# One transformer layer: two gated feed-forward blocks around a 16-head attention mixer

A Trainium2 kernel in raw Bass, and a series of changes to it. Each change is traced through the code, then its result is given.

SP streams weight pieces into three `raw` slots; ScalarE copies each half to `whi`, VectorE writes the remainder to `wlo`, and four half slots feed the matmuls. PE accumulates blocks alternately in `acc[0]` and `acc[1]`; ScalarE's `copy_main` and VectorE's `add_halves` join the two column halves of each block. In the mixer, the slot of head H projects q, k and v while earlier heads are normalised, scored, passed through a softmax and multiplied with their values; a tail finishes the last heads among the first output-projection blocks. Order between engines, and mostly also between two instructions of one engine, comes from counting semaphores such as `weights_used`, `block_summed` and `mix_ready`. `Count` turns a head or block index into the semaphore value to wait for.

## The inputs

The reference program's inputs, by name, type and shape:

~~~text
x: float32 [1, 256, 2048]
ffn1_norm: float32 [1, 2048]
ffn1_w_in: float32 [1, 2048, 11008]
ffn1_w_out: float32 [1, 5504, 2048]
mix_norm: float32 [1, 2048]
w_in: float32 [1, 2048, 6152]
q_norm_a: float32 [1, 128]
k_norm_a: float32 [1, 128]
q_norm_b: float32 [1, 128]
k_norm_b: float32 [1, 128]
forget_bias: float32 [1, 8]
rel_bias_table: float32 [32, 8]
w_out: float32 [1, 2048, 2048]
ffn2_norm: float32 [1, 2048]
ffn2_w_in: float32 [1, 2048, 11008]
ffn2_w_out: float32 [1, 5504, 2048]
~~~

## The kernel

This version passes the check below. Parts that the changes do not touch are left out, as marked.

~~~python
import math
from contextlib import ExitStack
import numpy as np
import concourse.bass as bass
from concourse import mybir
P = 128
D_MODEL, SEQ, HEAD_DIM = 2048, 256, 128
D_FF = ((8 * D_MODEL // 3 + 127) // 128) * 128
KT = D_MODEL // P
FT = D_FF // P
TB = SEQ // P
H_A = H_B = 8
N_HEADS = H_A + H_B
D_A = H_A * HEAD_DIM
EPS = 1e-6
SCALE = HEAD_DIM ** -0.5
MASKED = -1e30
NUM_BUCKETS, MAX_DISTANCE = 32, 2048
PATTERNS = ((128, 1), (512, 4), (2048, 16))
VEC = 384
HALF = KT // 2
OUT_TILES = [min(KT, FT - KT * t) for t in range(3)]
RAW_SLOTS, HALF_SLOTS = 3, 4
UNROLL = 6
FFN_IN = [0, 0]
FFN_OUT = [0, 0]
FFN_OUT[0] = 2 * FT
HEADS = FFN_OUT[0] + 3 * KT
W_OUT = HEADS + 3 * N_HEADS
FFN_IN[1] = W_OUT + KT
FFN_OUT[1] = FFN_IN[1] + 2 * FT
END = FFN_OUT[1] + 3 * KT
B_FFN_IN, B_FFN_OUT = [0, 0], [0, 0]
B_FFN_OUT[0] = 2 * FT
B_HEADS = B_FFN_OUT[0] + KT
B_W_OUT = B_HEADS + 3 * N_HEADS
B_FFN_IN[1] = B_W_OUT + KT
B_FFN_OUT[1] = B_FFN_IN[1] + 2 * FT
class Count:
    def __init__(self, off, reg=None, step=0):
        self.off, self.reg, self.step = off, reg, step
    def __add__(self, k):
        return Count(self.off + k, self.reg, self.step)
    def __sub__(self, k):
        return self + (-k)
    def __mul__(self, k):
        return Count(self.off * k, self.reg, self.step * k)
    def __floordiv__(self, k):
        assert self.step % k == 0
        return Count(self.off // k, self.reg, self.step // k)
    def __mod__(self, k):
        assert self.step % k == 0
        return self.off % k
    def exists(self):
        return self.off >= 0
    def value(self):
        return self.off if self.reg is None or not self.step else self.reg * self.step + self.off
def wait(eng, sem, count):
    if isinstance(count, int):
        count = Count(count)
    assert count.reg is None or count.off >= 0
    if count.reg is None and count.off <= 0:
        return
    eng.wait_ge(sem, count.value())
def cols(index, size):
    return bass.ds((index * size).value(), size)
def layer(nc, io, out):
    f32, f32r = mybir.dt.float32, mybir.dt.float32r
    ALU, ACT, AX = mybir.AluOpType, mybir.ActivationFunctionType, mybir.AxisListType
    ctx = ExitStack()
    with ctx:
        base = -(-nc.sbuf_base // 64) * 64
        place = [base]
        def sb(name, shape, dtype=f32):
            size = -(-int(np.prod(shape[1:])) * 4 // 32) * 32
            t = nc.alloc_sbuf_tensor_at(name, shape, dtype, offset=place[0])
            place[0] += size
            return t
# ... lines 79 to 83 left out
        wlo = sb("wlo", [P, HALF_SLOTS, HALF, P], f32r)
        main = sb("main", [P, 2, SEQ])
        total = sb("total", [P, 2, SEQ])
        xsq = sb("xsq", [P, 2, SEQ])
        ssq = sb("ssq", [P, SEQ])
        rstd = sb("rstd", [P, SEQ])
        gate_at = place[0]
        gate, silu, up, act_f = (sb(n, [P, SEQ]) for n in ("gate", "silu", "up", "act_f"))
        ident = sb("ident", [P, P])
        gain_rows = sb("gain_rows", [KT, P])
        gain_rows2 = sb("gain_rows2", [2 * KT + 4, P])
        gains = sb("gains", [P, 64])
        gqk = sb("gqk", [P, 2])
        inv_d = sb("inv_d", [P, 1])
        inv_h = sb("inv_h", [P, 1])
        inv_hr = sb("inv_hr", [P, 1], f32r)
        neg_half = sb("neg_half", [P, TB])
        xss4 = sb("xss4", [P, TB, 4])
        xss = sb("xss", [P, TB])
        xms = sb("xms", [P, TB])
        xrs = sb("xrs", [P, TB])
        f_bias = sb("f_bias", [H_B, 1])
# ... lines 106 to 128 left out
        hsq = xsq
        hsq_hi, hsq_lo = (sb(n, [P, 2, 2 * SEQ], f32r) for n in ("hsq_hi", "hsq_lo"))
        prob, pnorm, probT = (sb(n, [P, 3 * P]) for n in ("prob", "pnorm", "probT"))
        f_main, f_tot, f_exp = (t[0:H_B, :] for t in (gate, silu, up))
        nlfT = sb("nlfT", [P, TB, H_B])
        ncum = sb("ncum", [P, TB, H_B])
        hms, hrs = (sb(n, [P, 2 * SEQ]) for n in ("hms", "hrs"))
        hcorr = nc.alloc_sbuf_tensor_at("hcorr", [P, 2 * SEQ], f32, offset=gate_at)
        mx, nmx, den, rden = (sb(n, [P, TB]) for n in ("mx", "nmx", "den", "rden"))
        ends.append(place[0])
        assert max(ends) <= nc.sbuf_usable_end, (ends, nc.sbuf_usable_end)
        place[0] = xs_at
        x_final = sb("x_final", [P, 2, SEQ])
        ost = sb("ost", [P, 2, TB, P])
        def ps(name):
            return ctx.enter_context(nc.psum_tensor(name, [P, 512], f32))
# ... lines 145 to 149 left out
        scratch = nc.dram_tensor("bias_vectors", (H_A, P, VEC), f32).ap()
        def sem(name):
            return ctx.enter_context(nc.semaphore(name))
# ... lines 153 to 171 left out
        f_psum, f_copied, f_step, f_exped, nlf_ready, nlfT_psum, nlfT_ready, ncum_psum, ncum_ready, row_psum, d_built = (
            sem(n) for n in ("f_psum", "f_copied", "f_step", "f_exped", "nlf_ready", "nlfT_psum", "nlfT_ready",
                             "ncum_psum", "ncum_ready", "row_psum", "d_built"))
        q_ready, k_ready, v_ready, inv_hr_ready = (
            sem(n) for n in ("q_ready", "k_ready", "v_ready", "inv_hr_ready"))
        squared, squared_hi, squared_ready = (sem(n) for n in ("squared", "squared_hi", "squared_ready"))
        hms_psum, hms_ready, hlog_ready, hrs_guessed, hcorr_step, hrs_ready, qn_ready, kn_ready = (
            sem(n) for n in ("hms_psum", "hms_ready", "hlog_ready", "hrs_guessed", "hcorr_step", "hrs_ready", "qn_ready", "kn_ready"))
        vN_psum, vN_ready, logit_psum, logit_ready, max_ready, nmax_ready, exp_ready = (
            sem(n) for n in ("vN_psum", "vN_ready", "logit_psum", "logit_ready", "max_ready", "nmax_ready", "exp_ready"))
        den_ready, rden_ready, prob_ready, probT_psum, probT_ready, o_psum, mix_hi, mix_ready = (
            sem(n) for n in ("den_ready", "rden_ready", "prob_ready", "probT_psum", "probT_ready", "o_psum", "mix_hi", "mix_ready"))
        ost_psum, ost_ready = sem("ost_psum"), sem("ost_ready")
        stored = [sem("stored0"), sem("stored1")]
        def x_tile(j):
            return xT[:, cols(j, SEQ)]
        def x_split(j, part):
            return xs[:, bass.ds(j.value(), 1), part, :].rearrange("p a s -> p (a s)")
        def d_tile(head, lo, hi):
            at = (head // 2 + (H_A if head % 2 else 0)) * (3 * P)
            return dmat[:, bass.ds((at + lo).value(), hi - lo)]
        def mix_tile(head, part):
            at = head // 2 + (H_A if head % 2 else 0)
            return mix[:, bass.ds(at.value(), 1), part, :].rearrange("p a s -> p (a s)")
# ... lines 196 to 200 left out
        def _(sp):
            def piece(n, src, tiles=KT):
                wait(sp, weights_lo, (n - RAW_SLOTS + 1) * 2)
                sp.dma_start(raw[:, n % RAW_SLOTS, 0:tiles, :], src).then_inc(raw_full[n % RAW_SLOTS], 16)
            sp.dma_start(gain_rows[:], io["ffn1_norm"][0].rearrange("(k p) -> k p", p=P)).then_inc(gains_loaded, 16)
            x_rows = io["x"][0].rearrange("(b p) d -> p b d", p=P)
            for c in range(4):
                w = D_MODEL // 4
                sp.dma_start(x_in[:, :, c * w:(c + 1) * w], x_rows[:, :, c * w:(c + 1) * w]).then_inc(x_loaded[c], 16)
            for u in range(2):
                w_in = io[f"ffn{u + 1}_w_in"][0].rearrange("(k p) f -> p k f", p=P)
                w_out = io[f"ffn{u + 1}_w_out"][0].rearrange("(t p) d -> p t d", p=P)
                def in_piece(q, n):
                    c = (q // 2) * P + (D_FF if q % 2 else 0)
                    piece(n, w_in[:, :, bass.ds(c.value(), P)])
                for q in range(2):
                    in_piece(Count(q), Count(FFN_IN[u] + q))
                with sp.Fori(0, (2 * FT - 2) // UNROLL) as i:
                    for q in range(2, 2 + UNROLL):
                        in_piece(Count(q, i, UNROLL), Count(FFN_IN[u] + q, i, UNROLL))
                with sp.Fori(0, KT // 2) as i:
                    for q in range(UNROLL):
                        j, t = Count(q // 3, i, 2), q % 3
                        piece(Count(FFN_OUT[u] + q, i, UNROLL),
                              w_out[:, KT * t:KT * t + OUT_TILES[t], cols(j, P)], OUT_TILES[t])
                if u == 0:
                    w_mix = io["w_in"][0].rearrange("(k p) f -> p k f", p=P)
                    with sp.Fori(0, N_HEADS // 2) as i:
                        for q in range(UNROLL):
                            c = Count((q // 3) * 3 * D_A + (q % 3) * D_A, i, HEAD_DIM)
                            piece(Count(HEADS + q, i, UNROLL), w_mix[:, :, bass.ds(c.value(), P)])
                    w_o = io["w_out"][0].rearrange("(k p) d -> p k d", p=P)
                    for j in range(4):
                        piece(Count(W_OUT + j), w_o[:, :, j * P:(j + 1) * P])
                    with sp.Fori(0, (KT - 4) // UNROLL) as i:
                        for q in range(UNROLL):
                            piece(Count(W_OUT + 4 + q, i, UNROLL), w_o[:, :, cols(Count(4 + q, i, UNROLL), P)])
        @block.gpsimd
        def _(pool):
            pool.memset(inv_d[:], 1.0 / D_MODEL).then_inc(small_set, 1)
            pool.memset(inv_h[:], 1.0 / HEAD_DIM).then_inc(small_set, 1)
            pool.memset(neg_half[:], -0.5).then_inc(small_set, 1)
            pool.memset(ident[:], 0.0).then_inc(ident_zero, 1)
            pool.wait_ge(ident_zero, 1)
            pool.affine_select(out=ident[:], in_=ident[:], compare_op=ALU.not_equal, fill=1.0, base=0,
                               pattern=[[-1, P]], channel_multiplier=1).then_inc(ident_ready, 1)
            pool.dma_start(table[:], io["rel_bias_table"]).then_inc(vec_loaded, 16)
            pool.dma_start(one_hot[:], io["c_one_hot"]).then_inc(vec_loaded, 16)
            pool.dma_start(vec_mask[:], io["c_vec_mask"]).then_inc(vec_loaded, 16)
            for s, name in enumerate(("mix_norm", "ffn2_norm")):
                pool.dma_start(gain_rows2[s * KT:(s + 1) * KT, :], io[name][0].rearrange("(k p) -> k p", p=P)).then_inc(gains2_loaded, 16)
            for s, name in enumerate(("q_norm_a", "k_norm_a", "q_norm_b", "k_norm_b")):
                pool.dma_start(gain_rows2[2 * KT + s:2 * KT + s + 1, :], io[name]).then_inc(gains2_loaded, 16)
            pool.dma_start(wf[:], io["w_in"][0].rearrange("(k p) f -> p k f", p=P)[:, :, 6 * D_A:6 * D_A + H_B]).then_inc(f_loaded, 16)
            pool.dma_start(f_bias[:], io["forget_bias"].rearrange("a h -> h a")).then_inc(f_loaded, 16)
            def add_square(X, j0):
                wait(pool, x_squared, X + 1)
                if j0:
                    wait(pool, xms_psum, X.off // KT)
                    pool.tensor_copy(ssq[:], xsq[:, X % 2, :]).then_inc(ssq_added, 1)
                else:
                    wait(pool, ssq_added, X)
                    pool.tensor_tensor(ssq[:], ssq[:], xsq[:, X % 2, :], ALU.add).then_inc(ssq_added, 1)
            def x_power(s):
                wait(pool, xms_ready, s + 1)
                pool.tensor_tensor(xrs[:], xms[:], neg_half[:], ALU.pow).then_inc(xrs_ready, 1)
            pool.wait_ge(small_set, 3)
            x_power(0)
            pool.wait_ge(vec_ready, 1)
            pool.dma_start(scratch, vec[:].rearrange("h (a v) -> h a v", a=1).to_broadcast([H_A, P, VEC])).then_inc(vec_stored, 16)
            for s in (1, 2):
                first = KT * (s - 1)
                add_square(Count(first), True)
                add_square(Count(first + 1), False)
                with pool.Fori(0, KT // 2 - 1) as i:
                    for j in range(2):
                        add_square(Count(first + 2 + j, i, 2), False)
                if s == 1:
                    pool.wait_ge(weights_used, 2 * HEADS)
                    pool.wait_ge(vec_stored, 16)
                    pool.dma_start(mult[:], io["c_mult"]).then_inc(mixer_loaded, 16)
                    pool.dma_start(causal[:], io["c_causal"]).then_inc(mixer_loaded, 16)
                    pool.dma_start(upper[:], io["c_upper"]).then_inc(mixer_loaded, 16)
                    d_a = dmat[:, 0:H_A * 3 * P].rearrange("p (h c) -> p h c", h=H_A)
                    for b in range(TB):
                        src = bass.AP(tensor=scratch.tensor, offset=SEQ - 1 - b * P,
                                      ap=[[VEC - 1, P], [P * VEC, H_A], [1, (b + 1) * P]])
                        pool.dma_start(d_a[:, :, b * P:b * P + (b + 1) * P], src).then_inc(mixer_loaded, 16)
                x_power(s)
        @block.tensor
        def _(pe):
            mm = nc.tensor.matmul
            def pair(bank, slot, kk, moving, first, last, m=P):
                mm(bank[:, 0:2 * SEQ], whi[:, slot, kk, :], moving.rearrange("p a s -> p (a s)"), start=first, stop=False,
                   skip_group_check=True)
                return mm(bank[:, SEQ:2 * SEQ], wlo[:, slot, kk, :], moving[:, 0, :], start=False, stop=last,
                          skip_group_check=True)
            def half(h, bank, tiles, k0, k_total, moving, before=None):
                wait(pe, weights_lo, h + 1)
                for kk in range(tiles):
# ... lines 301 to 303 left out
                    last = pair(bank, h % HALF_SLOTS, kk, moving[:, k, :, :], k == 0, k == k_total - 1)
                last.then_inc(weights_used, 1)
            def in_block(n, b, moving, before=None, between=None):
                wait(pe, block_summed, b - 1)
                half(n * 2, acc[b % 2], HALF, 0, KT, moving, before)
                if between:
                    between()
                half(n * 2 + 1, acc[b % 2], HALF, HALF, KT, moving, before)
            def out_block(n, b, before=None):
                wait(pe, block_summed, b - 1)
                for h in range(6):
                    half(n * 2 + h, acc[b % 2], half_tiles(h), HALF * h, FT, act, before)
            def x_stats(s):
                wait(pe, ssq_added, KT * s)
                for b in range(TB):
                    last = mm(ps_st[:, b:b + 1], ssq[:, b * P:(b + 1) * P], inv_d[:], start=True, stop=True)
                last.then_inc(xms_psum, 1)
            def x_spread(s):
                wait(pe, xrs_ready, s + 1)
                for b in range(TB):
                    last = mm(ps_bc[:, b * P:(b + 1) * P], xrs[:, b:b + 1].to_broadcast([P, P]), ident[:],
                              start=True, stop=True, skip_group_check=True)
                last.then_inc(rstd_psum, 1)
            pe.wait_ge(gains_loaded, 16)
            pe.wait_ge(ident_ready, 1)
            nc.tensor.transpose(ps_st[:, 0:KT], gain_rows[:], ident[0:KT, 0:KT]).then_inc(gains_psum, 1)
            for j in range(KT):
                if j % 4 == 0:
# ... lines 332 to 336 left out
            def small_products():
                pe.wait_ge(gains2_loaded, 6 * 16)
                pe.wait_ge(gains_ready, 1)
                rows = 2 * KT + 4
                nc.tensor.transpose(ps_st[:, 0:rows], gain_rows2[:], ident[0:rows, 0:rows]).then_inc(gains_psum, 1)
                pe.wait_ge(vec_loaded, 48)
                mm(ps_o[0:H_A, 0:VEC], table[:], one_hot[:], start=True, stop=True).then_inc(vec_psum, 1)
            def ffn_in(u, before, s):
                n, b = FFN_IN[u], B_FFN_IN[u]
                in_block(Count(n), Count(b), xs, before)
# ... lines 347 to 349 left out
                with pe.Fori(0, (2 * FT - 2) // UNROLL) as i:
                    for q in range(2, 2 + UNROLL):
                        in_block(Count(n + q, i, UNROLL), Count(b + q, i, UNROLL), xs)
            def tile_ready(first):
                return lambda k: wait(pe, x_ready, first + k + 1)
            small_products()
# ... lines 356 to 361 left out
            def head_stats(H):
                if not H.exists():
                    return
                wait(pe, squared_ready, H * 2 + 2)
                mm(ps_st[:], inv_hr[:].to_broadcast([P, P]), hsq_hi[:, H % 2, :], start=True, stop=False)
                mm(ps_st[:], inv_hr[:].to_broadcast([P, P]), hsq_lo[:, H % 2, :], start=False, stop=True).then_inc(hms_psum, 1)
            def v_turn(H):
                if not H.exists():
                    return
                wait(pe, v_ready, H + 1)
                wait(pe, vN_ready, H)
                for b in range(TB):
                    last = nc.tensor.transpose(ps_v[:, b * P:(b + 1) * P], vT[:, b * P:(b + 1) * P], ident[:])
                last.then_inc(vN_psum, 1)
            def logits(H):
                if not H.exists():
                    return
                wait(pe, qn_ready, H + 1)
                wait(pe, kn_ready, H + 1)
                mm(ps_l[:, 0:P], qn[:, 0:P], kn[:, 0:P], start=True, stop=True, skip_group_check=True)
                mm(ps_l[:, P:3 * P], qn[:, P:2 * P], kn[:], start=True, stop=True,
                   skip_group_check=True).then_inc(logit_psum, 1)
            def prob_turn(H):
                if not H.exists():
                    return
                wait(pe, prob_ready, H + 1)
                for c in range(3):
                    last = nc.tensor.transpose(ps_pt[:, c * P:(c + 1) * P], pnorm[:, c * P:(c + 1) * P], ident[:])
                last.then_inc(probT_psum, 1)
            def weighted(H):
                if not H.exists():
                    return
                wait(pe, probT_ready, H + 1)
                wait(pe, vN_ready, H + 1)
                wait(pe, mix_ready, H)
                mm(ps_o[:, 0:SEQ], vN[:, H % 2, 0, :], probT[:, 0:SEQ], start=True, stop=False, skip_group_check=True)
                mm(ps_o[:, P:SEQ], vN[:, H % 2, 1, :], probT[:, SEQ:3 * P], start=False, stop=True,
                   skip_group_check=True).then_inc(o_psum, 1)
            def forget_product():
                pe.wait_ge(wf_ready, 1)
                for k in range(KT):
                    mm(ps_l[0:H_B, 0:2 * SEQ], wf_hi[:, k, :], xs[:, k, :, :].rearrange("p a s -> p (a s)"),
                       start=k == 0, stop=False, skip_group_check=True)
                    last = mm(ps_l[0:H_B, SEQ:2 * SEQ], wf_lo[:, k, :], xs[:, k, 0, :], start=False, stop=k == KT - 1,
                              skip_group_check=True)
                last.then_inc(f_psum, 1)
            def forget_turn():
                pe.wait_ge(nlf_ready, 1)
                for b in range(TB):
                    last = nc.tensor.transpose(ps_v[:, b * H_B:(b + 1) * H_B], f_tot[:, b * P:(b + 1) * P], ident[0:H_B, 0:H_B])
                last.then_inc(nlfT_psum, 1)
            def forget_sums():
# ... lines 414 to 417 left out
                mm(ps_st[:, H_B:2 * H_B], upper[:, 1, P:SEQ], nlfT[:, 1, :], start=False, stop=True,
                   skip_group_check=True).then_inc(ncum_psum, 1)
                for h in range(H_B):
                    bank = row_banks[h % 2]
                    wait(pe, d_built, h - 1)
                    mm(bank[:, 0:SEQ], nlfT[:, 0, h:h + 1].to_broadcast([P, P]), upper[:, 0, :], start=True, stop=False,
                       skip_group_check=True)
                    mm(bank[:, P:SEQ], nlfT[:, 1, h:h + 1].to_broadcast([P, P]), upper[:, 1, P:SEQ], start=False, stop=True,
                       skip_group_check=True).then_inc(row_psum, 1)
            def head(n, b, H, before=None, forget=False):
                def stats_at(k):
                    if before:
                        before(k)
                    if k == 2:
                        head_stats(H - 1)
                in_block(n, b, xs, stats_at)
                if forget:
                    x_stats(1)
                    forget_product()
                    x_spread(1)
                in_block(n + 1, b + 1, xs)
                if forget:
                    forget_turn()
                v_turn(H - 1)
                prob_turn(H - 2)
                in_block(n + 2, b + 2, xs)
                if forget:
                    forget_sums()
                logits(H - 1)
                weighted(H - 2)
            for H in range(4):
                head(Count(HEADS + 3 * H), Count(B_HEADS + 3 * H), Count(H), tile_ready(KT) if H == 0 else None, H == 0)
            with pe.Fori(0, N_HEADS // 2 - 2) as i:
                for g in range(2):
                    head(Count(HEADS + 12 + 3 * g, i, 6), Count(B_HEADS + 12 + 3 * g, i, 6), Count(4 + g, i, 2))
            last_head = N_HEADS - 1
            def part(j, tiles, first=False):
                h0 = 2 * (W_OUT + j)
                for k in tiles:
                    if first and k == tiles[0]:
                        wait(pe, block_summed, B_W_OUT + j - 1)
                        wait(pe, weights_lo, h0 + 2)
                    done = pair(acc[(B_W_OUT + j) % 2], (h0 + k // HALF) % HALF_SLOTS, k % HALF, mix[:, k, :, :],
                                first and k == tiles[0], k == KT - 1)
                    if k in (HALF - 1, KT - 1):
                        done.then_inc(weights_used, 1)
            pe.wait_ge(mix_ready, last_head - 3)
            part(0, [0, 1], True)
            head_stats(Count(last_head))
            part(0, [2, 3, 4, 5, 8, 9, 10, 11, 12, 13])
            pe.wait_ge(mix_ready, last_head - 1)
            part(0, [6, 14])
            v_turn(Count(last_head))
            prob_turn(Count(last_head - 1))
            part(1, [0, 1, 2, 3, 4, 5, 6], True)
            weighted(Count(last_head - 1))
            part(1, [8, 9, 10])
            logits(Count(last_head))
            part(1, [11, 12, 13, 14])
            prob_turn(Count(last_head))
            weighted(Count(last_head))
            pe.wait_ge(mix_ready, last_head + 1)
            part(0, [7, 15])
            part(1, [7, 15])
            for j in range(2, 4):
                in_block(Count(W_OUT + j), Count(B_W_OUT + j), mix)
            with pe.Fori(0, (KT - 4) // UNROLL) as i:
                for q in range(4, 4 + UNROLL):
                    in_block(Count(W_OUT + q, i, UNROLL), Count(B_W_OUT + q, i, UNROLL), mix)
            def out_turn(j):
# ... lines 488 to 503 left out
        def _(act_e):
            A = nc.scalar.activation
            def split(h, tiles=HALF):
                n = h // 2
                slot, first = n % RAW_SLOTS, HALF * (h % 2)
                wait(act_e, raw_full[slot], (n // RAW_SLOTS + 1) * 16)
                wait(act_e, weights_used, h - HALF_SLOTS + 1)
                A(whi[:, h % HALF_SLOTS, 0:tiles, :], raw[:, slot, first:first + tiles, :], ACT.Copy).then_inc(weights_hi, 1)
            def copy_main(b, used):
                wait(act_e, weights_used, used)
                A(main[:, b % 2, :], acc[b % 2][:, 0:SEQ], ACT.Copy).then_inc(main_copied, 1)
            def x_split_hi(X, j):
                wait(act_e, x_updated, X + 1)
                A(x_split(j, 0), x_tile(j), ACT.Copy, scale=gains[:, bass.ds(X.value(), 1)]).then_inc(x_hi, 1)
            def x_square_free(X):
                wait(act_e, ssq_added, X - (KT + 1))
            def x_square(X, j):
                A(xsq[:, X % 2, :], x_tile(j), ACT.Square).then_inc(x_squared, 1)
            def copy_rstd(s):
                wait(act_e, rstd_psum, s + 1)
                A(rstd[:], ps_bc[:, 0:SEQ], ACT.Copy).then_inc(rstd_ready, 1)
            act_e.wait_ge(small_set, 2)
            A(xss4[:, 0, 0:1], inv_h[:], ACT.Square).then_inc(table_warm, 1)
            act_e.wait_ge(table_warm, 1)
            act_e.wait_ge(gains_ready, 1)
            for j in range(KT):
                x_split_hi(Count(j), Count(j))
                if j in (6, 11):
# ... lines 532 to 542 left out
            def hidden_early(u, p):
                copy_main(p + B_FFN_IN[u], (p + FFN_IN[u] + 1) * 2)
            def hidden_late(u, p, is_up):
                F = p // 2 + u * FT
# ... lines 547 to 598 left out
            def last_out(u):
                copy_main(Count(B_FFN_OUT[u] + KT - 1), Count(FFN_OUT[u] + 3 * KT) * 2)
            swiglu(0)
            def exps(H):
                if not H.exists():
                    return
                wait(act_e, nmax_ready, H + 1)
                for b in range(TB):
                    c = slice(b * P, b * P + (b + 1) * P)
                    last = A(prob[:, c], prob[:, c], ACT.Exp, bias=nmx[:, b:b + 1],
                             **({"accum_out": den[:, b:b + 1]} if H % 2 else {}))
                last.then_inc(exp_ready, 1)
            def copy_vN(H):
                if H.exists():
                    wait(act_e, vN_psum, H + 1)
                    A(vN[:, H % 2, :, :], ps_v[:, 0:SEQ].rearrange("p (b d) -> p b d", b=TB), ACT.Copy).then_inc(vN_ready, 1)
            def copy_probT(H):
                if H.exists():
                    wait(act_e, probT_psum, H + 1)
                    A(probT[:], ps_pt[:, 0:3 * P], ACT.Copy).then_inc(probT_ready, 1)
            def mix_split_hi(H):
                if H.exists():
                    wait(act_e, o_psum, H + 1)
                    A(mix_tile(H, 0), ps_o[:, 0:SEQ], ACT.Copy).then_inc(mix_hi, 1)
            def head_rstd(H):
                if H.exists():
                    wait(act_e, hms_ready, H + 1)
                    A(hrs[:], hms[:], ACT.Ln, scale=-2.0).then_inc(hlog_ready, 1)
                    wait(act_e, hlog_ready, H + 1)
                    A(hrs[:], hrs[:], ACT.Exp, scale=-0.5).then_inc(hrs_guessed, 1)
            def square_hi(H, c):
                wait(act_e, squared, H * 2 + (c + 1))
                A(hsq_hi[:, H % 2, c * SEQ:(c + 1) * SEQ], hsq[:, c, :], ACT.Copy).then_inc(squared_hi, 1)
            def head_slots(H, forget=False):
                n, b = H * 3 + (HEADS + 2), H * 3 + B_HEADS
                used = H * 6 + 2 * (HEADS + 1)
                split(n * 2)
                copy_main(b, used)
                if forget:
                    wait(act_e, f_psum, 1)
                    A(f_main, ps_l[0:H_B, 0:SEQ], ACT.Copy).then_inc(f_copied, 1)
                    copy_rstd(1)
                head_rstd(H - 1)
                split(n * 2 + 1)
                square_hi(H, 0)
                if forget:
                    wait(act_e, f_step, 4)
                    A(f_exp, f_main, ACT.Exp).then_inc(f_exped, 1)
                    wait(act_e, f_exped, 1)
                    A(f_exp, f_exp, ACT.Ln, bias=1.0).then_inc(f_exped, 1)
                split((n + 1) * 2)
                copy_main(b + 1, used + 2)
                if forget:
                    wait(act_e, nlfT_psum, 1)
                    A(nlfT[:], ps_v[:, 0:TB * H_B].rearrange("p (b h) -> p b h", b=TB), ACT.Copy).then_inc(nlfT_ready, 1)
                copy_vN(H - 1)
                copy_probT(H - 2)
                split((n + 1) * 2 + 1)
                square_hi(H, 1)
                split((n + 2) * 2)
                copy_main(b + 2, used + 4)
                mix_split_hi(H - 2)
                split((n + 2) * 2 + 1)
                exps(H - 1)
# ... lines 663 to 671 left out
                for g in range(2):
                    head_slots(Count(4 + g, i, 2))
            last_head = N_HEADS - 1
            head_rstd(Count(last_head))
            copy_vN(Count(last_head))
            copy_probT(Count(last_head - 1))
            exps(Count(last_head))
            mix_split_hi(Count(last_head - 1))
            copy_probT(Count(last_head))
            mix_split_hi(Count(last_head))
            def mixed_slot(n, j):
                split(n * 2)
                copy_main(j + B_W_OUT, (j + (W_OUT + 1)) * 2)
                split(n * 2 + 1)
                x_square_free(j + 2 * KT)
                x_split_hi(j + 2 * KT, j)
                x_square(j + 2 * KT, j)
# ... lines 689 to 702 left out
        def _(dve):
            V = nc.vector
            def split(h, tiles=HALF):
                n = h // 2
                slot, first = n % RAW_SLOTS, HALF * (h % 2)
                wait(dve, weights_hi, h + 1)
                V.tensor_tensor(wlo[:, h % HALF_SLOTS, 0:tiles, :], raw[:, slot, first:first + tiles, :],
                                whi[:, h % HALF_SLOTS, 0:tiles, :].bitcast(f32), ALU.subtract).then_inc(weights_lo, 1)
            def add_halves(b):
                wait(dve, main_copied, b + 1)
                V.tensor_tensor(total[:, b % 2, :], main[:, b % 2, :], acc[b % 2][:, SEQ:2 * SEQ], ALU.add).then_inc(block_summed, 1)
            def scaled(b, dest, done):
                wait(dve, block_summed, b + 1)
                V.tensor_tensor(dest, total[:, b % 2, :], rstd[:], ALU.mult).then_inc(done, 1)
            def x_split_lo(X, j):
                wait(dve, x_hi, X + 1)
                wait(dve, x_updated, X + 1)
                V.scalar_tensor_tensor(x_split(j, 1), x_tile(j), gains[:, bass.ds(X.value(), 1)],
                                       x_split(j, 0).bitcast(f32), ALU.mult, ALU.subtract).then_inc(x_ready, 1)
            def x_mean_square(s):
                wait(dve, xms_psum, s)
                V.tensor_scalar(xms[:], ps_st[:, 0:TB], EPS, None, ALU.add).then_inc(xms_ready, 1)
            dve.wait_ge(gains_psum, 1)
            V.tensor_copy(gains[:, 0:KT], ps_st[:, 0:KT]).then_inc(gains_ready, 1)
            dve.wait_ge(gains_ready, 1)
            for j in range(KT + 1):
# ... lines 729 to 737 left out
            dve.wait_ge(xss_ready, 1)
            V.tensor_scalar(xms[:], xss[:], 1.0 / D_MODEL, EPS, ALU.mult, ALU.add).then_inc(xms_ready, 1)
            split(Count(2))
            split(Count(3))
# ... lines 742 to 763 left out
            def hidden_late(u, p, is_up):
# ... lines 765 to 771 left out
                V.tensor_tensor(lo, act_f[:], hi.bitcast(f32), ALU.subtract).then_inc(act_ready, 1)
            def add_to_x(b, j, factor, dest=None):
                wait(dve, block_summed, b + 1)
                V.scalar_tensor_tensor(x_tile(j) if dest is None else dest, total[:, b % 2, :], factor, x_tile(j),
                                       ALU.mult, ALU.add).then_inc(x_updated, 1)
            def out_early(u, j):
                b = j + B_FFN_OUT[u]
# ... lines 779 to 816 left out
            def square(H, c, source):
                wait(dve, q_ready if c == 0 else k_ready, H + 1)
                V.tensor_tensor(hsq[:, c, :], source, source, ALU.mult).then_inc(squared, 1)
            def square_lo(H, c):
                wait(dve, squared_hi, H * 2 + (c + 1))
                V.tensor_tensor(hsq_lo[:, H % 2, c * SEQ:(c + 1) * SEQ], hsq[:, c, :],
                                hsq_hi[:, H % 2, c * SEQ:(c + 1) * SEQ].bitcast(f32), ALU.subtract).then_inc(squared_ready, 1)
            def head_mean_square(H):
                if H.exists():
                    wait(dve, hms_psum, H + 1)
                    V.tensor_scalar(hms[:], ps_st[:], EPS, -0.5, ALU.add, ALU.mult).then_inc(hms_ready, 1)
            def correct_head_rstd(H):
                if not H.exists():
                    return
                wait(dve, hrs_guessed, H + 1)
                V.tensor_tensor(hcorr[:], hrs[:], hrs[:], ALU.mult).then_inc(hcorr_step, 1)
                wait(dve, hcorr_step, H * 2 + 1)
                V.tensor_tensor(hcorr[:], hcorr[:], hms[:], ALU.mult).then_inc(hcorr_step, 1)
                wait(dve, hcorr_step, H * 2 + 2)
                V.scalar_tensor_tensor(hrs[:], hcorr[:], 1.5, hrs[:], ALU.add, ALU.mult).then_inc(hrs_ready, 1)
            def norm_qk(H):
                if H.exists():
                    wait(dve, hrs_ready, H + 1)
                    V.tensor_tensor(qn[:], qT[:, H % 2, :], hrs[:, 0:SEQ], ALU.mult).then_inc(qn_ready, 1)
                    V.scalar_tensor_tensor(kn[:], kT[:], gqk[:, H % 2:H % 2 + 1], hrs[:, SEQ:2 * SEQ],
                                           ALU.mult, ALU.mult).then_inc(kn_ready, 1)
            def softmax_max(H):
                if not H.exists():
                    return
                wait(dve, logit_psum, H + 1)
                V.tensor_tensor(prob[:], ps_l[:, 0:3 * P], d_tile(H, 0, 3 * P), ALU.add).then_inc(logit_ready, 1)
                wait(dve, logit_ready, H + 1)
                for b in range(TB):
                    last = V.reduce_max(mx[:, b:b + 1], prob[:, b * P:b * P + (b + 1) * P], AX.X)
                last.then_inc(max_ready, 1)
                wait(dve, max_ready, H + 1)
                V.tensor_scalar(nmx[:], mx[:], -1.0, None, ALU.mult).then_inc(nmax_ready, 1)
            def softmax_norm(H):
                if not H.exists():
                    return
                wait(dve, exp_ready, H + 1)
                if H % 2 == 0:
                    for b in range(TB):
                        c = slice(b * P, b * P + (b + 1) * P)
                        last = V.scalar_tensor_tensor(prob[:, c], prob[:, c], 1.0, mult[:, c], ALU.mult, ALU.mult,
                                                      accum_out=den[:, b:b + 1])
                    last.then_inc(den_ready, 1)
                    wait(dve, den_ready, H // 2 + 1)
                V.reciprocal(rden[:], den[:]).then_inc(rden_ready, 1)
                wait(dve, rden_ready, H + 1)
                for b in range(TB):
                    c = slice(b * P, b * P + (b + 1) * P)
                    last = V.tensor_scalar(pnorm[:, c], prob[:, c], rden[:, b:b + 1], None, ALU.mult)
                last.then_inc(prob_ready, 1)
            def mix_split_lo(H):
                if H.exists():
                    wait(dve, mix_hi, H + 1)
                    V.tensor_tensor(mix_tile(H, 1), ps_o[:, 0:SEQ], mix_tile(H, 0).bitcast(f32), ALU.subtract).then_inc(mix_ready, 1)
            def forget_gate():
                wait(dve, f_copied, 1)
                V.tensor_tensor(f_tot, f_main, ps_l[0:H_B, SEQ:2 * SEQ], ALU.add).then_inc(f_step, 1)
                wait(dve, f_step, 1)
                V.tensor_tensor(f_tot, f_tot, rstd[0:H_B, :], ALU.mult).then_inc(f_step, 1)
                wait(dve, f_step, 2)
                V.tensor_scalar(f_tot, f_tot, f_bias[:], None, ALU.add).then_inc(f_step, 1)
                wait(dve, f_step, 3)
                V.scalar_tensor_tensor(f_main, f_tot, -1.0, f_tot, ALU.mult, ALU.min).then_inc(f_step, 1)
                wait(dve, f_step, 4)
                V.tensor_scalar(f_tot, f_tot, -1.0, 0.0, ALU.mult, ALU.max).then_inc(f_step, 1)
            def forget_bias_tiles():
                wait(dve, ncum_psum, 1)
                V.tensor_copy(ncum[:], ps_st[:, 0:TB * H_B].rearrange("p (b h) -> p b h", b=TB)).then_inc(ncum_ready, 1)
                wait(dve, ncum_ready, 1)
                dve.wait_ge(mixer_loaded, 5 * 16)
# ... lines 891 to 898 left out
            def head_slots(H, forget=False):
                n, b = H * 3 + (HEADS + 2), H * 3 + B_HEADS
                split(n * 2)
                if forget:
                    x_mean_square(1)
                add_halves(b)
                if forget:
                    wait(dve, rstd_ready, 2)
                scaled(b, qT[:, H % 2, :], q_ready)
                square(H, 0, qT[:, H % 2, :])
                if forget:
                    forget_gate()
                correct_head_rstd(H - 1)
                norm_qk(H - 1)
                split(n * 2 + 1)
                if forget:
                    wait(dve, f_step, 5)
                    wait(dve, f_exped, 2)
                    V.tensor_tensor(f_tot, f_tot, f_exp, ALU.add).then_inc(nlf_ready, 1)
                square_lo(H, 0)
                split((n + 1) * 2)
                add_halves(b + 1)
                wait(dve, kn_ready, H)
                scaled(b + 1, kT[:], k_ready)
                square(H, 1, kT[:])
                split((n + 1) * 2 + 1)
                square_lo(H, 1)
                split((n + 2) * 2)
                add_halves(b + 2)
                scaled(b + 2, vT[:], v_ready)
                if forget:
                    forget_bias_tiles()
                softmax_max(H - 1)
                mix_split_lo(H - 2)
                split((n + 2) * 2 + 1)
                head_mean_square(H)
                softmax_norm(H - 1)
            split(Count(2 * HEADS))
            split(Count(2 * HEADS + 1))
            split(Count(2 * HEADS + 2))
            out_early(0, Count(KT - 1))
            split(Count(2 * HEADS + 3))
            out_late(0, Count(KT - 1))
            for H in range(4):
                head_slots(Count(H), H == 0)
            with dve.Fori(0, N_HEADS // 2 - 2) as i:
                for g in range(2):
                    head_slots(Count(4 + g, i, 2))
            last_head = N_HEADS - 1
            correct_head_rstd(Count(last_head))
            norm_qk(Count(last_head))
            softmax_max(Count(last_head))
            mix_split_lo(Count(last_head - 1))
            softmax_norm(Count(last_head))
            mix_split_lo(Count(last_head))
            def mixed_slot(n, j):
                b = j + B_W_OUT
                split(n * 2)
                add_halves(b)
                add_to_x(b, j, 1.0)
                split(n * 2 + 1)
                x_split_lo(j + 2 * KT, j)
# ... lines 961 to 991 left out
def kernel(**inputs):
# ... lines 993 to 996 left out
    io = {name: nc.dram_tensor(name, a.shape, mybir.dt.from_np(a.dtype), kind="ExternalInput").ap() for name, a in arrays.items()}
    out = nc.dram_tensor("out", (1, SEQ, D_MODEL), mybir.dt.float32, kind="ExternalOutput").ap()
# ... lines 999 to 1002 left out
~~~

## The check

Each version is built for the chip and then run in the instruction-level simulator with its race detector on. The run must end, and the outputs must be finite and agree with the reference within bounds. A version can fail by a data race (a PSUM bank conflict among them), a semaphore race, a deadlock, NaN or inf, wrong values, a read of memory that it has not written, or a refusal by the build. The simulator fills memory that was never written with NaN and refuses most reads of bytes that still belong to an earlier tile.

## Change 1, to the kernel above

~~~diff
--- before.py
+++ after.py
@@ -96,6 +96,7 @@
         gqk = sb("gqk", [P, 2])
         inv_d = sb("inv_d", [P, 1])
         inv_h = sb("inv_h", [P, 1])
+        three_halves = sb("three_halves", [P, 1])
         inv_hr = sb("inv_hr", [P, 1], f32r)
         neg_half = sb("neg_half", [P, TB])
         xss4 = sb("xss4", [P, TB, 4])
@@ -425,16 +426,12 @@
                     mm(bank[:, P:SEQ], nlfT[:, 1, h:h + 1].to_broadcast([P, P]), upper[:, 1, P:SEQ], start=False, stop=True,
                        skip_group_check=True).then_inc(row_psum, 1)
             def head(n, b, H, before=None, forget=False):
-                def stats_at(k):
-                    if before:
-                        before(k)
-                    if k == 2:
-                        head_stats(H - 1)
-                in_block(n, b, xs, stats_at)
+                in_block(n, b, xs, before)
                 if forget:
                     x_stats(1)
                     forget_product()
                     x_spread(1)
+                head_stats(H - 1)
                 in_block(n + 1, b + 1, xs)
                 if forget:
                     forget_turn()
@@ -461,19 +458,17 @@
                                 first and k == tiles[0], k == KT - 1)
                     if k in (HALF - 1, KT - 1):
                         done.then_inc(weights_used, 1)
+            head_stats(Count(last_head))
             pe.wait_ge(mix_ready, last_head - 3)
-            part(0, [0, 1], True)
-            head_stats(Count(last_head))
-            part(0, [2, 3, 4, 5, 8, 9, 10, 11, 12, 13])
+            part(0, [0, 1, 2, 3, 4, 5, 8, 9, 10, 11, 12, 13], True)
             pe.wait_ge(mix_ready, last_head - 1)
             part(0, [6, 14])
             v_turn(Count(last_head))
             prob_turn(Count(last_head - 1))
             part(1, [0, 1, 2, 3, 4, 5, 6], True)
+            logits(Count(last_head))
             weighted(Count(last_head - 1))
-            part(1, [8, 9, 10])
-            logits(Count(last_head))
-            part(1, [11, 12, 13, 14])
+            part(1, [8, 9, 10, 11, 12, 13, 14])
             prob_turn(Count(last_head))
             weighted(Count(last_head))
             pe.wait_ge(mix_ready, last_head + 1)
@@ -638,9 +633,9 @@
                     wait(act_e, f_psum, 1)
                     A(f_main, ps_l[0:H_B, 0:SEQ], ACT.Copy).then_inc(f_copied, 1)
                     copy_rstd(1)
-                head_rstd(H - 1)
                 split(n * 2 + 1)
                 square_hi(H, 0)
+                head_rstd(H - 1)
                 if forget:
                     wait(act_e, f_step, 4)
                     A(f_exp, f_main, ACT.Exp).then_inc(f_exped, 1)
@@ -908,16 +903,17 @@
                 square(H, 0, qT[:, H % 2, :])
                 if forget:
                     forget_gate()
-                correct_head_rstd(H - 1)
-                norm_qk(H - 1)
                 split(n * 2 + 1)
                 if forget:
                     wait(dve, f_step, 5)
                     wait(dve, f_exped, 2)
                     V.tensor_tensor(f_tot, f_tot, f_exp, ALU.add).then_inc(nlf_ready, 1)
                 square_lo(H, 0)
+                head_mean_square(H - 1)
                 split((n + 1) * 2)
                 add_halves(b + 1)
+                correct_head_rstd(H - 1)
+                norm_qk(H - 1)
                 wait(dve, kn_ready, H)
                 scaled(b + 1, kT[:], k_ready)
                 square(H, 1, kT[:])
@@ -931,7 +927,6 @@
                 softmax_max(H - 1)
                 mix_split_lo(H - 2)
                 split((n + 2) * 2 + 1)
-                head_mean_square(H)
                 softmax_norm(H - 1)
             split(Count(2 * HEADS))
             split(Count(2 * HEADS + 1))
@@ -945,6 +940,7 @@
                 for g in range(2):
                     head_slots(Count(4 + g, i, 2))
             last_head = N_HEADS - 1
+            head_mean_square(Count(last_head))
             correct_head_rstd(Count(last_head))
             norm_qk(Count(last_head))
             softmax_max(Count(last_head))
~~~

The change moves `head_stats`, `head_rstd` and the q/k normalisation of head `H - 1` to later points in the next head's slot, reorders the tail's products, and allocates an unused `three_halves`. Two things are to be checked: whether every read of `ps_st` ends before the next writer of that bank starts, and whether the tail's waits form no cycle with `logits(Count(last_head))` ahead of `weighted(Count(last_head - 1))`.

`head_stats(H)` fills all of `ps_st` behind `wait(pe, squared_ready, H * 2 + 2)`. `square_lo(H, 1)` raises that count, and VectorE issues it after `head_mean_square(H - 1)` in the same slot. The Trainium skill's page "PSUM — Partial Sum Buffer" calls VectorE's queue strict FIFO, and `correct_head_rstd(H - 1)` between the two awaits `hrs_guessed`, which rests on that read's `hms_ready`, so head H - 1's read is over. In head 0, `x_mean_square(1)` precedes the `nlf_ready` increment that `forget_turn` awaits ahead of `forget_sums`. `head_stats` of head 0 only moves later on PE, so every wait that stood in front of it still does.

In the tail, `logits(Count(last_head))` needs `qn_ready` and `kn_ready` at 16. That chain runs back through `norm_qk`, `hrs_guessed`, `hms_ready` and `hms_psum` to `head_stats`, now PE's first tail call.

`weighted(Count(last_head - 1))` needs `probT_ready` at 15. ScalarE makes that copy before `exps(Count(last_head))`, needing of the tail's PE calls only `head_stats`, `v_turn` and `prob_turn`, all earlier on PE. `exps` then needs the logits and `mix_split_hi` needs `o_psum` at 15; neither PE call waits on them, so no circle closes.

Verdict: it passes the check.

Result: the version passed the check.

## Change 2, to the kernel above

~~~diff
--- before.py
+++ after.py
@@ -451,7 +451,7 @@
                 for g in range(2):
                     head(Count(HEADS + 12 + 3 * g, i, 6), Count(B_HEADS + 12 + 3 * g, i, 6), Count(4 + g, i, 2))
             last_head = N_HEADS - 1
-            def part(j, tiles, first=False):
+            def part(j, tiles, first=False, used=0):
                 h0 = 2 * (W_OUT + j)
                 for k in tiles:
                     if first and k == tiles[0]:
@@ -459,26 +459,29 @@
                         wait(pe, weights_lo, h0 + 2)
                     done = pair(acc[(B_W_OUT + j) % 2], (h0 + k // HALF) % HALF_SLOTS, k % HALF, mix[:, k, :, :],
                                 first and k == tiles[0], k == KT - 1)
-                    if k in (HALF - 1, KT - 1):
-                        done.then_inc(weights_used, 1)
+                if used:
+                    done.then_inc(weights_used, used)
             pe.wait_ge(mix_ready, last_head - 3)
             part(0, [0, 1], True)
             head_stats(Count(last_head))
             part(0, [2, 3, 4, 5, 8, 9, 10, 11, 12, 13])
+            v_turn(Count(last_head))
             pe.wait_ge(mix_ready, last_head - 1)
             part(0, [6, 14])
-            v_turn(Count(last_head))
+            part(1, [0, 1, 2, 3, 4, 5, 6], True)
             prob_turn(Count(last_head - 1))
-            part(1, [0, 1, 2, 3, 4, 5, 6], True)
+            part(1, [8, 9])
             weighted(Count(last_head - 1))
-            part(1, [8, 9, 10])
             logits(Count(last_head))
-            part(1, [11, 12, 13, 14])
+            part(1, [10, 11, 12, 13, 14])
+            pe.wait_ge(mix_ready, last_head)
+            part(0, [7], used=1)
+            part(1, [7])
             prob_turn(Count(last_head))
             weighted(Count(last_head))
             pe.wait_ge(mix_ready, last_head + 1)
-            part(0, [7, 15])
-            part(1, [7, 15])
+            part(0, [15], used=2)
+            part(1, [15], used=1)
             for j in range(2, 4):
                 in_block(Count(W_OUT + j), Count(B_W_OUT + j), mix)
             with pe.Fori(0, (KT - 4) // UNROLL) as i:
@@ -675,8 +678,8 @@
             head_rstd(Count(last_head))
             copy_vN(Count(last_head))
             copy_probT(Count(last_head - 1))
+            mix_split_hi(Count(last_head - 1))
             exps(Count(last_head))
-            mix_split_hi(Count(last_head - 1))
             copy_probT(Count(last_head))
             mix_split_hi(Count(last_head))
             def mixed_slot(n, j):
@@ -947,8 +950,8 @@
             last_head = N_HEADS - 1
             correct_head_rstd(Count(last_head))
             norm_qk(Count(last_head))
+            mix_split_lo(Count(last_head - 1))
             softmax_max(Count(last_head))
-            mix_split_lo(Count(last_head - 1))
             softmax_norm(Count(last_head))
             mix_split_lo(Count(last_head))
             def mixed_slot(n, j):
~~~

The change reorders the tail's matmuls, moves the split of head `last_head - 1`'s output forward, and gives `part` an explicit `used` increment. Two things are to be checked: whether each value of `weights_used` is reached only after all halves up to that count are consumed, and whether the new order around `weighted(Count(last_head - 1))` and `logits(Count(last_head))` leaves no circular wait among the engines.

With FT = 43, `HEADS` is 134 and `W_OUT` is 182, so `weights_used` enters the tail at 364. `part(0, [7], used=1)` makes it 365 after tiles 0 to 7 of the first block. `part(1, [7])` adds nothing. `part(0, [15], used=2)` makes it 367: tiles 8 to 15 of the first block and 0 to 7 of the second are consumed. `part(1, [15], used=1)` makes 368. Matmuls complete in program order, so each value is earned. `copy_main` for block `B_W_OUT` waits for 366, which the count passes only with tile 15.

`weighted(Count(last_head - 1))` needs `probT_ready` at 15, which rests on `v_turn` and `prob_turn`, both earlier on PE. ScalarE's `mix_split_hi` then needs only `o_psum` at 15.

VectorE issues `norm_qk(Count(last_head))` before `mix_split_lo(Count(last_head - 1))`, so `logits` waits for nothing behind `weighted`. `softmax_max` and `exps` follow. Head 14's output is tile 7, and `pe.wait_ge(mix_ready, last_head)` needs only that `mix_split_lo`. No wait leads back to itself.

Verdict: it passes the check.

Result: the version passed the check.

## Change 3, on top of change 1

~~~diff
--- before.py
+++ after.py
@@ -96,7 +96,6 @@
         gqk = sb("gqk", [P, 2])
         inv_d = sb("inv_d", [P, 1])
         inv_h = sb("inv_h", [P, 1])
-        three_halves = sb("three_halves", [P, 1])
         inv_hr = sb("inv_hr", [P, 1], f32r)
         neg_half = sb("neg_half", [P, TB])
         xss4 = sb("xss4", [P, TB, 4])
@@ -919,6 +918,7 @@
                 square(H, 1, kT[:])
                 split((n + 1) * 2 + 1)
                 square_lo(H, 1)
+                norm_qk(H - 1)
                 split((n + 2) * 2)
                 add_halves(b + 2)
                 scaled(b + 2, vT[:], v_ready)
@@ -941,7 +941,6 @@
                     head_slots(Count(4 + g, i, 2))
             last_head = N_HEADS - 1
             head_mean_square(Count(last_head))
-            correct_head_rstd(Count(last_head))
             norm_qk(Count(last_head))
             softmax_max(Count(last_head))
             mix_split_lo(Count(last_head - 1))
~~~

The change removes `three_halves`, adds a `norm_qk(H - 1)` call after `square_lo(H, 1)`, and deletes the tail's `correct_head_rstd` call. Two things are to be checked: whether every `norm_qk(H - 1)` call finds head `H - 1`'s keys in `kT` and keeps `qn_ready` and `kn_ready` in step with `logits`, and whether `hrs_ready` reaches the count that `norm_qk(Count(last_head))` waits for.

`norm_qk(H - 1)` now stands twice in each slot. In the slot of head 1, the first call raises `qn_ready` and `kn_ready` to 1, which is all that `logits` of head 0 waits for. The second call waits only for `hrs_ready` at 1, already reached, and writes `qn` again.

Its newest word from PE comes through `square_lo(H, 1)`: ScalarE's `square_hi(H, 1)` stands behind `copy_vN(H - 1)`, which waits for `v_turn`. On PE, `in_block(n + 2, b + 2, xs)` and then `logits(H - 1)` come after `v_turn`. No wait orders that read of `qn` against the second write, so this is a data race.

That write repeats the same queries, but the next one puts wrong keys in `kn`: `scaled(b + 1, kT[:], k_ready)` has already stored head H's keys in `kT`. The deleted tail call also leaves `hrs_ready` at 15 where `norm_qk(Count(last_head))` waits for 16. Wrong values show only in the output and that stall only in the tail; the race is met in head 1's slot.

Verdict: it fails with a data race.

Result: the version failed with a data race.

~~~text
RaceCondition: Single-core race (core 0)
WRITE(qn_95) without proper synchronization with prior op READ(qn_95) which is PE instruction #4419, but this WRITE is only synchronized with PE instructions through #4386.
Prior Instruction I-1731 :  PE Matmult wait:S[kn_ready]>=1 out=[dt.float32@ps_l_set:[[512, 128], [1, 128]]] in=[dt.float32@kn_96_set:[[256, 128], [1, 128]], dt.float32@qn_95_set:[[256, 128], [1, 128]]] start_tensor_calc=True stop_tensor_calc=True tile_size=(128, 128) tile_position=(0, 0) 
Current Instruction I-5444 : DVE TensorTensor wait:S[hrs_ready]>=1 out=[dt.float32@qn_95_set:[[256, 128], [1, 256]]] in=[dt.float32@qT_92_set:[[512, 128], [1, 256]], dt.float32@hrs_106_set:[[512, 128], [1, 256]]] op=AluOpType.mult  update:S[qn_ready]++1
~~~

## Change 4, on top of change 1

~~~diff
--- before.py
+++ after.py
@@ -96,7 +96,6 @@
         gqk = sb("gqk", [P, 2])
         inv_d = sb("inv_d", [P, 1])
         inv_h = sb("inv_h", [P, 1])
-        three_halves = sb("three_halves", [P, 1])
         inv_hr = sb("inv_hr", [P, 1], f32r)
         neg_half = sb("neg_half", [P, TB])
         xss4 = sb("xss4", [P, TB, 4])
@@ -914,7 +913,6 @@
                 add_halves(b + 1)
                 correct_head_rstd(H - 1)
                 norm_qk(H - 1)
-                wait(dve, kn_ready, H)
                 scaled(b + 1, kT[:], k_ready)
                 square(H, 1, kT[:])
                 split((n + 1) * 2 + 1)
~~~

The change removes the unused `three_halves` tensor and deletes VectorE's wait on `kn_ready` before the next head's keys are written. Two things are to be checked: whether `norm_qk(H - 1)` is known to have finished reading `kT` when `scaled(b + 1, kT[:], k_ready)` writes it, and whether the remaining waits on `kn_ready` still order `kn` between VectorE and `logits`.

In the slot of head H, VectorE issues `add_halves(b + 1)`, the three steps of `correct_head_rstd(H - 1)`, the two instructions of `norm_qk(H - 1)` and then `scaled(b + 1, kT[:], k_ready)`. The second `norm_qk` instruction reads `kT` and raises `kn_ready`; `scaled` overwrites `kT` directly behind it.

The one wait inside `scaled` is on `block_summed` at b + 2. `add_halves(b + 1)` raised that before `norm_qk` began, so it says nothing about the read. The latest count VectorE has awaited from itself is `hrs_ready`, from the last correction step, which also precedes the read. The Trainium skill's page "VectorE: DVE Perf Modes" calls the gap between two ops a start-to-start gap, not a data-visibility fence, so adjacency on the queue is no wait. The write to `kT` is unordered against its reader: a data race, met in head 1's slot, where `norm_qk` first does work.

The other `kn_ready` wait, in `logits`, still covers `kn`, and `softmax_max` awaits `logit_psum` before `kn` is rewritten.

Verdict: it fails with a data race.

Result: the version failed with a data race.

~~~text
RaceCondition: Single-core race (core 0)
WRITE(kT_93) without proper synchronization with prior op READ(kT_93) which is DVE instruction #672, but this WRITE is only synchronized with DVE instructions through #670.
Prior Instruction I-5433 : DVE TensorScalarPtr out=[dt.float32@kn_96_set:[[256, 128], [1, 256]]] in=[dt.float32@kT_93_set:[[256, 128], [1, 256]], dt.float32@gqk_67_set:[[2, 128], [1, 1]], dt.float32@hrs_106_set+256:[[512, 128], [1, 256]]] op0=AluOpType.mult reverse0=False op1=AluOpType.mult reverse1=False apply_transpose=False is_tensor_scalar_addr=False is_scalar_tensor_tensor=True is_tensor_tensor_scan=False negate_second_output=False  update:S[kn_ready]++1
[cut]
~~~

## Change 5, on top of change 2

~~~diff
--- before.py
+++ after.py
@@ -459,8 +459,8 @@
                         wait(pe, weights_lo, h0 + 2)
                     done = pair(acc[(B_W_OUT + j) % 2], (h0 + k // HALF) % HALF_SLOTS, k % HALF, mix[:, k, :, :],
                                 first and k == tiles[0], k == KT - 1)
-                if used:
-                    done.then_inc(weights_used, used)
+                    if k in (HALF - 1, KT - 1):
+                        done.then_inc(weights_used, 1)
             pe.wait_ge(mix_ready, last_head - 3)
             part(0, [0, 1], True)
             head_stats(Count(last_head))
~~~

The change makes `part` again increment `weights_used` by one at tiles `HALF - 1` and `KT - 1`, ignoring `used`, while the reordered tail stays. Two things are to be checked: whether `copy_main` for block `B_W_OUT` reads its `acc` bank only after tile 15 is added, and whether `split` refills a `whi` or `wlo` slot only after its last matmul.

`weights_used` stands at 364 when the tail starts, because `W_OUT` is 182. The reordered calls now count `part(0, [7], used=1)` as 365 and `part(1, [7])` as 366. Tile 15 of the first block comes later, behind `pe.wait_ge(mix_ready, last_head + 1)`. `copy_main` for block `B_W_OUT` asks for exactly 366, so it may read `acc[0]` without tile 15: one fault.

`split` refills a slot on `wait(act_e, weights_used, h - HALF_SLOTS + 1)`. Head 15's slot ended with half 367. Half 369 goes to slot 369 % 4 = 1 and waits for 366. Slot 1 holds half 365, tiles 8 to 15 of the first block, and tile 15 is still unread.

PE's wait for `mix_ready` at 16 reaches back, through `mix_split_lo`, to ScalarE's last `mix_split_hi`. The refill of `whi` follows that on ScalarE, with its own wait already met, so nothing orders it against tile 15's read: a data race. Both faults meet at tile 15's matmul, and its weights are read before its sums reach `acc[0]`, so `whi` is met first.

Verdict: it fails with a data race.

Result: the version failed with a data race.

~~~text
RaceCondition: Single-core race (core 0)
READ(whi_52) without proper synchronization with prior op WRITE(whi_52) which is Activation instruction #816, but this READ is only synchronized with Activation instructions through #813.
Prior Instruction I-4281 : ACT Activation wait:S[weights_used]>=366 out=[dt.float32r@whi_52_set+1024:[[4096, 128], [1, 1024]]] in=[dt.float32@raw_51_set+3072:[[6144, 128], [1, 1024]], 0, 1, 0] func=ActivationFunctionType.Copy  update:S[weights_hi]++1
Current Instruction I-2392 :  PE Matmult wait:S[mix_ready]>=16 out=[dt.float32@acc0_set:[[512, 128], [1, 512]]] in=[dt.float32r@mix_87_set+7680:[[8192, 128], [1, 512]], dt.float32r@whi_52_set+1920:[[4096, 128], [1, 128]]] start_tensor_calc=False stop_tensor_calc=False tile_size=(128, 128) tile_position=(0, 0) 
~~~

## Change 6, on top of change 1

~~~diff
--- before.py
+++ after.py
@@ -96,7 +96,6 @@
         gqk = sb("gqk", [P, 2])
         inv_d = sb("inv_d", [P, 1])
         inv_h = sb("inv_h", [P, 1])
-        three_halves = sb("three_halves", [P, 1])
         inv_hr = sb("inv_hr", [P, 1], f32r)
         neg_half = sb("neg_half", [P, TB])
         xss4 = sb("xss4", [P, TB, 4])
@@ -618,7 +617,7 @@
             def head_rstd(H):
                 if H.exists():
                     wait(act_e, hms_ready, H + 1)
-                    A(hrs[:], hms[:], ACT.Ln, scale=-2.0).then_inc(hlog_ready, 1)
+                    A(hrs[:], hms[:], ACT.Ln).then_inc(hlog_ready, 1)
                     wait(act_e, hlog_ready, H + 1)
                     A(hrs[:], hrs[:], ACT.Exp, scale=-0.5).then_inc(hrs_guessed, 1)
             def square_hi(H, c):
~~~

The change removes the unused `three_halves` tensor and drops `scale=-2.0` from the `ACT.Ln` in `head_rstd`. Two things are to be checked: whether `hms`, as `head_mean_square` writes it, is a value whose unscaled logarithm gives the intended guess in `hrs`, and whether `correct_head_rstd`, reading the same `hms`, brings that guess to the reciprocal root.

`head_mean_square` writes `V.tensor_scalar(hms[:], ps_st[:], EPS, -0.5, ALU.add, ALU.mult)`. `ps_st` holds sums of squares weighted by 1 / `HEAD_DIM`, which are not negative. Adding 1e-6 makes every element positive, and the factor -0.5 makes every element of `hms` negative, no greater than -5e-7. An activation computes `func(scale * in + bias)`. With `scale=-2.0` the factor cancelled and the argument was the mean square plus `EPS`. With the scale gone, `Ln` receives the negative number itself, for all 128 partitions and 512 columns. The logarithm has no real value there, so the activation on `hms` gives NaN throughout, for the first time for head 0, in the slot of head 1.

`correct_head_rstd` forms `hrs * hrs * hms + 1.5` and multiplies by `hrs`. With `hms` at -0.5 times the mean square, that is the Newton step for a reciprocal root, so its reader does need the negative value. The step cannot restore a guess that is NaN: each product with `hrs` stays NaN. The semaphores are untouched, and the arithmetic fails at the `Ln`.

Verdict: it produces NaN or inf.

Result: the version produced NaN or inf.

~~~text
NonfiniteError: dt.float32@hms_105_set:[[512, 128], [1, 512]]_acted has 65536 nan elements, 100%
~~~
